# A change to a kernel

A Trainium2 kernel in raw Bass. Each change is traced through the code before it is run; then its result is given, and at the end why.

## The inputs

From the reference program:

~~~python
D_MODEL = 1024
BATCH = 1
SEQ = 512
DEPTH = 2
CTX_LEN = 256
GRID_W = 64
N_MIXERS = 2
N_A_LAYERS = (DEPTH + N_MIXERS - 1) // N_MIXERS
N_B_LAYERS = DEPTH // N_MIXERS
DN_HEADS = 8
DN_HEAD_DIM = D_MODEL // DN_HEADS
DN_INNER = DN_HEADS * DN_HEAD_DIM
DN_CONV = 5
DN_CHUNK = 64
DN_PROJ = 4 * DN_INNER + 4 * DN_HEADS
DA_HEADS = 8
DA_HEAD_DIM = D_MODEL // (2 * DA_HEADS)
DA_INNER = 2 * DA_HEADS * DA_HEAD_DIM
DA_QBLOCK = 128
ROPE_BASE = 10000.0
PEER_HEADS = 8
PEER_NKEYS = 128
PEER_NEXPERTS = PEER_NKEYS * PEER_NKEYS
PEER_DKEY = 256
PEER_TOPK = 16
PEER_TOKBLOCK = 128
PEER_V_SCALE = 0.5
ADA_SCALE = 0.5
EPS = 1e-6
kernel_name = 'hybrid_deltanet_diffattn_peer_dit'
~~~

The reference program's inputs, by name, type and shape:

~~~text
x: float32 [1, 512, 1024]
c: float32 [1, 1024]
ctx: float32 [1, 256, 1024]
c_ctx: float32 [1024]
ada_w: float32 [2, 1024, 6144]
ada_b: float32 [2, 6144]
norm1_g: float32 [2, 1024]
norm2_g: float32 [2, 1024]
dn_w_in: float32 [1, 1024, 4128]
dn_conv: float32 [1, 5, 3072]
dn_a_log: float32 [1, 2, 8]
dn_dt_bias: float32 [1, 2, 8]
dn_norm_g: float32 [1, 128]
dn_w_out: float32 [1, 1024, 1024]
da_w_qkv: float32 [1, 1024, 3072]
da_q_norm_g: float32 [1, 64]
da_k_norm_g: float32 [1, 64]
da_lambda: float32 [1, 4, 64]
da_subln_g: float32 [1, 128]
da_w_out: float32 [1, 1024, 1024]
peer_wq: float32 [2, 1024, 2048]
peer_keys: float32 [2, 8, 2, 128, 128]
peer_u: float32 [2, 16384, 1024]
peer_v: float32 [2, 16384, 1024]
~~~

## The kernel

This version passes the check below. Parts that the changes do not touch are left out, as marked.

~~~python
from contextlib import ExitStack
import math
import numpy as np
import concourse.bass as bass
from concourse import mybir
F32 = mybir.dt.float32
F32R = mybir.dt.float32r
U32 = mybir.dt.uint32
ALU = mybir.AluOpType
ACT = mybir.ActivationFunctionType
AX = mybir.AxisListType
ds = bass.ds
D = 1024
KC = D // 128
CTX, LAT = 256, 512
# ... lines 16 to 26 left out
O_ADA, O_DN, O_DNOUT, O_WQ0, O_U0, O_V0, O_QKV, O_DAOUT, O_WQ1, O_U1, O_V1, O_END = (
    0, 12, 16, 17, 19, 35, 51, 54, 55, 57, 73, 89)
ADA = 8 * O_DN
# ... lines 30 to 33 left out
def const_table():
# ... lines 35 to 46 left out
    where, at, cols = {}, 0, []
# ... lines 48 to 58 left out
def backbone(nc, io, where):
    with ExitStack() as ctx:
        sems = {}
        def sem(name):
            if name not in sems:
                sems[name] = ctx.enter_context(nc.semaphore(name))
            return sems[name]
        NCONST = max(where.values()) + 128
        spot = [1152]
        def here():
            return spot[0]
        def at(name, shape, dt=F32, place=None):
            words = int(np.prod(shape[1:]))
            if place is None:
                place = spot[0]
                spot[0] += 4 * words
            return nc.alloc_sbuf_tensor_at(name, shape, dt, offset=place)
        const = at("const", [128, NCONST])
        def C(name):
            return const[:, where[name]:where[name] + 128]
        raw = at("raw", [128, 4, KC, 128])
        wH = at("weight_high", [128, 2, KC, 128], F32R)
# ... lines 81 to 86 stand in the diff
        mod = at("mod", [128, 96, 2])
        gates = at("gates", [128, 6, NCH, 16])
        small = at("small", [128, 512])
        PROD0 = 16 * T
        arena0 = here()
        prodH = at("prod_high", [128, 2, 4, T], F32R, place=arena0 + 4 * PROD0)
        prodL = at("prod_low", [128, 2, 4, T], F32R, place=arena0 + 4 * (PROD0 + 8 * T))
        ARENA = 34 * T + 8
        arena = at("arena", [128, ARENA])
        assert here() <= 229368
        lin = ctx.enter_context(nc.psum_tensor("lin", [128, 4, 512], F32))
        aux = ctx.enter_context(nc.psum_tensor("aux", [128, 4, 512], F32))
# ... lines 99 to 104 left out
        cond = params[:, 0:16].rearrange("p (k c) -> p k c", c=2)
# ... lines 106 to 115 left out
        def Rg(a, w):
            assert a + w <= ARENA
            return arena[:, a:a + w]
        qkvT = Rg(0, 24 * T).rearrange("p (t n) -> p t n", n=T)
        zT = Rg(24 * T, 8 * T).rearrange("p (t n) -> p t n", n=T)
# ... lines 121 to 126 stand in the diff
        hflat = hT[:, :, :].rearrange("p k n -> p (k n)")
        xp = [hflat[:, b * XPW:(b + 1) * XPW] for b in range(2)]
        co = [hflat[:, (2 + b) * XPW:(3 + b) * XPW] for b in range(2)]
        sq = [hflat[:, 4 * XPW + b * T:4 * XPW + (b + 1) * T] for b in range(2)]
        rt = [xp[b][:, 0:T] for b in range(2)]
        sq2 = [Rg(b * T, T) for b in range(2)]
        rt2 = [Rg((2 + b) * T, T) for b in range(2)]
        beta, g_, negG, negE, kdf, dec = (gates[:, n, :, :] for n in range(6))
        blocks = [Rg(SCR + 512 * n, 512) for n in range(2)] + \
                 [x[:, 512 * n:512 * n + 512] for x in (low, hflat) for n in range(KC * T // 512)]
# ... lines 137 to 139 left out
        (kts, vts, gby, vt, egq, Em, eb, AT, Tm, Um, dl) = ([blk[2 * n + d] for d in range(2)] for n in range(11))
        state = [blk[22 + n] for n in range(4)]
        pqT = Rg(0, 16 * T).rearrange("p (m n) -> p m n", n=T)
# ... lines 143 to 147 left out
        cand = Rg(X0, 2048).rearrange("p (m n) -> p m n", n=256)
        sc = Rg(Y0, 2048).rearrange("p (m n) -> p m n", n=128)
        cand2 = Rg(Y0, 2048).rearrange("p (m n) -> p m n", n=256)
        eq = Rg(Y0, 2048)
        sp_ = [Rg(S0 + 128 * n, 128) for n in range(16)]
        tv = Rg(S0, 256).rearrange("p (m n) -> p m n", n=16)
        ti = Rg(S0 + 256, 256).bitcast(U32).rearrange("p (m n) -> p m n", n=16)
        tf = Rg(S0 + 512, 256).rearrange("p (m n) -> p m n", n=16)
# ... lines 156 to 159 left out
        chosen = [sp_[12], sp_[13], sp_[14]]
        gsum = sp_[15]
        idx = Rg(S0 + 2048, 3 * T).rearrange("p (k n) -> p k n", n=T)
        gl = [Rg(S0 + 2048 + (3 + b) * T, T) for b in range(2)]
# ... lines 164 to 171 stand in the diff
        hb = [Rg((32 + b) * T, T) for b in range(2)]
        qT = Rg(0, 8 * T).rearrange("p (c n) -> p c n", n=T)
        kT = Rg(8 * T, 8 * T).rearrange("p (c n) -> p c n", n=T)
        vtok = Rg(16 * T, 8 * T).rearrange("p (c n) -> p c n", n=D)
        A0 = 24 * T
        qst = Rg(A0, D).rearrange("p (c n) -> p c n", n=128)
        pr = [[Rg(A0 + D + (2 * b + c) * T, T) for c in range(2)] for b in range(2)]
        wtt = [Rg(A0 + D + 4 * T, T).rearrange("p (c n) -> p c n", n=128)] * 2
        lamv = Rg(A0 + D + 5 * T, 256).rearrange("p (a b n) -> p a b n", a=2, b=2)
        rope = Rg(A0 + D + 5 * T + 256, 2 * LAT).rearrange("p (a n) -> p a n", a=2)
        rtmp = [[Rg(A0 + D + (2 * b + c) * T, LAT) for c in range(2)] for b in range(2)]
        assert A0 + D + 5 * T + 256 + 2 * LAT <= ARENA
        sqa, rta = [pr[0][0], pr[0][1]], [pr[1][0], pr[1][1]]
        w_ready = [sem(f"weight_ready{i}") for i in range(8)]
        tile_done, lin_free = sem("tile_done"), sem("lin_free")
        raw_used, w_high, v_half = sem("raw_used"), sem("weight_high"), sem("v_half")
# ... lines 188 to 191 left out
        class Steps:
            def __init__(self, eng, name):
                self.eng, self.sem, self.n = eng, sem(name), 0
# ... lines 195 to 197 left out
            def wait(self):
                self.eng.wait_ge(self.sem, self.n)
# ... lines 200 to 202 left out
            def restart(self):
                self.eng.sem_clear(self.sem)
                self.n = 0
        def heads4(x):
# ... lines 207 to 226 stand in the diff
                sp.wait_ge(sem("h_done"), H_END)
                sp.dma_start(io["out"], hT[:, :, CTX:T]).then_inc(sem("out_done"), 16)
                sp.wait_ge(sem("out_done"), 16)
        @block.tensor
# ... lines 231 to 237 stand in the diff
                nc.tensor.matmul(out, w(wH), a(aL, prodL), start=False, stop=False)
                return nc.tensor.matmul(out, w(wL), a(aH, prodH), start=False, stop=stop)
            def lin_octet(o, off, segs=ALL, more=None):
                def tile(i):
                    pe.wait_ge(lin_free, o * 8 + (i + 1 + off))
                    for k, (a, w) in enumerate(segs):
                        for kc in range(KC):
                            last = parts(lin[:, 2 * (i % 2) + k, 0:w], lambda x: x[:, i % 2, kc, :],
                                         lambda x, _: x[:, kc, a:a + w], kc == 0, kc == KC - 1)
                    return last
# ... lines 248 to 254 stand in the diff
                for kc in range(KC):
                    pe.wait_ge(sem("norm_sq"), 8 * q + kc + 1)
                    for k, (a, w) in enumerate(segs):
                        last = nc.tensor.matmul(aux[:, k, 0:w], C("mean1024"), nT[:, kc, a:a + w],
                                                start=kc == 0, stop=kc == KC - 1)
                last.then_inc(sem("norm_sum"), 1)
            def peer(L, segs):
                o_wq, o_u, o_v, nt, u0, off = peer_shape(L)
                pe.wait_ge(sem("norm_done"), 16 * (2 * L + 2))
                with pe.Fori(o_wq, o_wq + 2) as o:
                    lin_octet(o, off, segs)
                pe.wait_ge(sem("keys_ready"), 16 * (L + 1))
                with pe.Fori(0, nt) as n:
                    pe.wait_ge(sem("tk_query"), n + (u0 + 1))
                    for m in range(16):
                        last = nc.tensor.matmul(aux[:, m // 4, 128 * (m % 4):128 * (m % 4) + 128], qs[:, m, :],
# ... lines 271 to 274 left out
                    for k in range(3):
                        last = nc.tensor.transpose(aux[:, 0, 128 * k:128 * k + 128], chosen[k], C("ident"))
# ... lines 277 to 280 left out
                with pe.Fori(0, 8) as n:
                    def quads(i):
                        for q in range(nt * i // 2, nt * (i + 1) // 2):
                            pe.wait_ge(sem("gb_hot"), n * (4 * nt) + (q0 + q + 1))
# ... lines 285 to 292 stand in the diff
                    return
                with pe.Fori(o_u + nt + 8, o_v) as o:
                    lin_octet(o, off, segs)
# ... lines 296 to 302 stand in the diff
                            pe.wait_ge(lin_free, o * 16 + (2 * i + s + 1 + offv))
                            for k, (a, w) in enumerate(segs):
                                for c in range(4):
                                    last = parts(lin[:, 2 * s + k, 0:w], lambda x: x[:, i % 2, 4 * s + c, :],
                                                 lambda _, x: x[:, i // 4, c, a:a + w], c == 0, c == 3)
                            last.then_inc(tile_done if s else v_half, 1)
            def head_norm(base, iters, ones, segs, sq=sq):
                with pe.Fori(0, iters) as n:
                    for b in range(2):
                        pe.wait_ge(sem("hn_sq"), n * 2 + (base + b + 1))
                        pe.wait_ge(sem("hn_root"), n * 2 + (base + b + 1))
                        for k, (a, w) in enumerate(segs):
                            last = nc.tensor.matmul(aux[:, 2 * b + k, 0:w], ones, sq[b][:, a:a + w],
# ... lines 316 to 330 stand in the diff
            pe.wait_ge(sem("norm_done"), 16)
            pe.wait_ge(sem("wab_ready"), 16)
            for t in range(NCH):
                for kc in range(KC):
                    for k, x in enumerate((aL, aH)):
                        last = nc.tensor.matmul(aux[:, 2, 32 * t:32 * t + 32],
                                                x[:, kc, 128 * t:128 * t + 128].bitcast(F32), wab[:, kc, :],
                                                start=kc + k == 0, stop=kc + k == KC)
            last.then_inc(sem("gate_sum"), 1)
            with pe.Fori(O_DN, O_DN + 4) as o:
# ... lines 341 to 344 left out
            for d in range(2):
                nc.tensor.matmul(aux[:, 3, 0:96].rearrange("p (c n) -> p c n", n=16)[:, :, 8 * d:8 * d + 8],
                                 C(f"until{d}"), g_[:, :, 8 * d:8 * d + 8], start=True, stop=True)
            nc.tensor.matmul(aux[:, 3, 128:224], C("ones"), g_.rearrange("p c n -> p (c n)"),
                             start=True, stop=True).then_inc(sem("gate_tot"), 1)
            pe.wait_ge(sem("gates_done"), 1)
            head_norm(0, 8, C("ones"), ALL)
            if STOP <= 2:
                return
            P = [[lin[:, 2 * d + k, :].rearrange("p (h n) -> p h n", n=128) for k in range(2)] for d in range(2)]
            def each(out, lhs, rhs, start=True, stop=True, op=None):
# ... lines 356 to 361 stand in the diff
                    def bank(d, k):
                        pe.wait_ge(sem(f"bank_read{d}{k}"), n * (2 * USES[k]) + hg * USES[k] + use[d][k] + DB(k))
                        use[d][k] += 1
                        return P[d][k]
                    def full(d, k, last):
                        last.then_inc(sem(f"bank_full{d}{k}"), 1)
                    for d in range(2):
                        pe.wait_ge(sem(f"staged{d}"), n * 4 + 2 * hg + 1)
                        full(d, 0, each(bank(d, 0), lambda h: gby[d][:, h, :], lambda h: C(f"until{d}")))
                    for d in range(2):
                        pe.wait_ge(sem(f"staged{d}"), n * 4 + 2 * hg + 2)
                        full(d, 1, each(bank(d, 1), lambda h: kts[d][:, h, :], lambda h: kts[d][:, h, :]))
                    for d in range(2):
                        out = bank(d, 0)
                        for h in range(4):
                            last = nc.tensor.transpose(out[:, h, :], vts[d][:, h, :], C("ident"))
                        full(d, 0, last)
                    for d in range(2):
                        full(d, 1, each(bank(d, 1), lambda h: kts[d][:, h, :],
                                        lambda h: qkvT[:, 4 * hg + h, ds(chunk[d] * 128, 128)]))
                    for d in range(2):
                        full(d, 0, each(bank(d, 0), lambda h: AT[d][:, h, :], lambda h: C("ident")))
                    for lv in range(1, 7):
                        for d in range(2):
                            pe.wait_ge(sem(f"inverse{d}"), n * 14 + 7 * hg + lv + 0)
                            full(d, 0, each(bank(d, 0), lambda h: AT[d][:, h, :], lambda h: Tm[d][:, h, :]))
# ... lines 388 to 395 stand in the diff
                        pe.wait_ge(sem(f"state_ready{d}"), n * 2 + hg + 1)
                        full(d, 1, each(bank(d, 1), lambda h: kts[d][:, h, :], lambda h: state[2 * hg + d][:, h, :]))
                    for d in range(2):
                        out = bank(d, 0)
                        for h in range(4):
                            last = nc.tensor.transpose(out[:, h, :], kts[d][:, h, :], C("ident"))
                        full(d, 0, last)
                    for d in range(2):
                        pe.wait_ge(sem(f"inverse{d}"), n * 14 + 7 * hg + 7)
                        out = bank(d, 1)
                        full(d, 1, each(out, lambda h: Um[d][:, h, :], lambda h: eb[d][:, h, :]))
                    for d in range(2):
                        pe.wait_ge(sem(f"q_decayed{d}"), n * 2 + hg + 1)
                        out0, out1 = bank(d, 0), bank(d, 1)
                        for h in range(4):
                            nc.tensor.matmul(out0[:, h, :], state[2 * hg + d][:, h, :], egq[d][:, h, :],
# ... lines 412 to 457 left out
            with pe.Fori(0, LAT // 128) as n:
# ... lines 459 to 468 left out
                for h in range(8):
# ... lines 470 to 473 left out
                    for j in range(NCH):
                        last = nc.tensor.transpose(lin[:, j // 3, (j % 3) * 128:(j % 3) * 128 + 128],
                                                   pr[h % 2][0][:, 128 * j:128 * j + 128], C("ident"))
# ... lines 477 to 479 left out
                    for j in range(NCH):
                        last = nc.tensor.matmul(lin[:, 2, 0:128], vtok[:, j, 128 * h:128 * h + 128], wtt[h % 2][:, j, :],
                                                start=j == 0, stop=j == NCH - 1)
                    last.then_inc(sem("at_out"), 1)
            head_norm(40, 4, C("mean128"), ONLY_LAT, sqa)
# ... lines 485 to 487 left out
                return
            norm(3, ONLY_LAT)
            peer(1, ONLY_LAT)
        @block.scalar
# ... lines 492 to 498 stand in the diff
                if ahead:
                    high(o, i + 2)
            def norm(q, segs, h_count):
                t0 = segs[0][0]
                if h_count:
                    act.wait_ge(sem("h_done"), h_count)
                for kc in range(KC):
                    nc.scalar.activation(nT[:, kc, t0:T], hT[:, kc, t0:T], ACT.Square).then_inc(sem("norm_sq"), 1)
                act.wait_ge(sem("norm_sum"), q + 1)
                for k, (a, w) in enumerate(segs):
                    last = nc.scalar.activation(nrt[:, a:a + w], aux[:, k, 0:w], ACT.Ln, bias=eps)
                step(last)
                nc.scalar.activation(nrt[:, t0:T], nrt[:, t0:T], ACT.Exp, scale=-0.5).then_inc(sem("norm_root"), 1)
                for kc in range(KC):
                    act.wait_ge(sem("norm_scaled"), 8 * q + kc + 1)
# ... lines 514 to 525 left out
            def peer(L, segs):
                o_wq, o_u, o_v, nt, u0, off = peer_shape(L)
                t0 = segs[0][0]
                act.dma_start(keys, io["keys"][L]).then_inc(sem("keys_ready"), 16)
                copy_octets(o_wq, 2, lambda m, i: pqT[:, ds(m * 8 + i, 1), :], segs)
                act.wait_ge(lin_free, 8 * (o_wq + 2) + off + 2)
                def gelu(u, i):
                    o = u + o_u
                    used(o, i)
                    act.wait_ge(sem(f"h_stored{i % 2}"), u * 64 + 16 * (64 * L + i // 2 + 1))
                    for k, (a, w) in enumerate(segs):
                        last = nc.scalar.activation(gl[i % 2][:, a:a + w], lin[:, 2 * (i % 2) + k, 0:w], ACT.Gelu)
                    last.then_inc(lin_free, 1)
                    act.wait_ge(lin_free, o * 8 + (i + 3 + off))
                    act.dma_start(gelu_dram[ds(u * 8 + i, 1), :, t0:T].rearrange("o p n -> (o p) n"),
                                  gl[i % 2][:, t0:T]).then_inc(sem(f"h_stored{i % 2}"), 16)
                with act.Fori(0, nt) as n:
                    step.restart()
                    nc.scalar.copy(qs, pqT[:, :, ds(n * 128 + t0, 128)]).then_inc(sem("tk_query"), 1)
# ... lines 545 to 556 left out
                act.sem_inc(sem("idx_ready"), 1)
# ... lines 558 to 560 left out
                with act.Fori(0, 8) as n:
                    for i in range(8):
                        gelu(n + nt, i)
                        for q in range(nt * i // 2, nt * (i + 1) // 2):
                            m, b = q // 4, q // 4 % 2
                            if q % 4 == 0:
                                act.wait_ge(sem(f"gb_stored{b}"), n * (8 * nt) + 16 * (4 * u0 + m // 2 + 1))
                            act.wait_ge(sem("gb_sum"), n * (4 * nt) + (q0 + q + 5))
                            out = stage[b].rearrange("p (g t c) -> p t g c", g=NG, c=8)
                            nc.scalar.copy(out[:, 4 * (q % 4):4 * (q % 4) + 4, :, :],
                                           aux[:, q % 4, :].rearrange("p (t g c) -> p t g c", t=4, c=8))\
                                .then_inc(sem("gb_kept"), 1)
                            if q % 4 == 3:
                                act.wait_ge(sem("gb_kept"), n * (4 * nt) + (q0 + q + 5))
                                act.dma_start(gate_dram[:, :, ds(n * (128 * nt) + (8 * TB * m + 8 * t0), 8 * TB)]
                                              .rearrange("g p x -> p g x"),
# ... lines 577 to 588 stand in the diff
                        .then_inc(sem(f"gg_ready{b}"), 16)
                def load_gelu(c, b):
                    act.dma_start(hb[b][:, t0:T], gelu_dram[ds(c, 1), :, t0:T].rearrange("o p n -> (o p) n"))\
                        .then_inc(sem(f"hb_ready{b}"), 16)
                def product(c, i, ahead):
                    act.wait_ge(sem("p_mul"), c + (128 * L + 1))
                    nc.scalar.copy(prodH[:, i // 4, i % 4, t0:T], hb[i % 2][:, t0:T]).then_inc(sem("p_high"), 1)
                    if ahead:
                        act.wait_ge(sem("p_done"), c + (128 * L + 1))
                        load_gelu(c + 2, i % 2)
                def v_octet(v, b, last=2):
                    o = v + o_v
                    for i in range(8):
                        if last or i < 4:
                            act.wait_ge(tile_done, o * 8 + (4 * (i // 4) - ADA))
                            product(v * 8 + (i + 4), (i + 4) % 8, last or i < 2)
                        if i == 3 and last == 2:
                            load_gates(v + 2, b)
                        used(o, i, L == 0 or last or i < 6)
                load_gates(0, 0)
# ... lines 609 to 616 stand in the diff
                v_octet(14, 0, 1)
                v_octet(15, 1, 0)
            def head_norm(base, iters, src, segs, e, sq=sq, rt=rt, split=False):
                t0 = segs[0][0]
                with act.Fori(0, iters) as n:
# ... lines 622 to 627 left out
                    for b in range(2):
                        act.wait_ge(sem("hn_sum"), n * 2 + (base + b + 3))
                        act.wait_ge(sem("hn_out"), n * 2 + (base + b + 1))
                        for k, (a, w) in enumerate(segs):
                            last = nc.scalar.activation(rt[b][:, a:a + w], aux[:, 2 * b + k, 0:w], ACT.Ln, bias=e)
                        step.mark(last)
                    step.wait()
# ... lines 635 to 640 stand in the diff
            for x in ("at_exp", "at_turned", "at_kept", "at_used"):
                act.sem_inc(sem(x), 1)
            act.sem_inc(sem("gb_kept"), 4)
            act.sem_inc(sem("gb_sum"), 4)
            for b in range(2):
                act.sem_inc(sem(f"gb_stored{b}"), 16)
                act.sem_inc(sem(f"h_stored{b}"), 16)
            for x in ("bank_read00", "bank_read01", "bank_read10", "bank_read11"):
# ... lines 649 to 654 stand in the diff
            for i in range(2):
                high(O_DN, i)
            norm(0, ALL, 0)
            act.wait_ge(sem("pads_ready"), 1)
            with act.Fori(0, 3) as n:
                def silu(i):
                    b = i % 2
                    act.wait_ge(sem("conv_done"), n * 8 + (i + 3))
                    nc.scalar.activation(qkvT[:, ds(n * 8 + i, 1), 0:CTX], co[b][:, 0:CTX].unsqueeze(1), ACT.Silu)
                    nc.scalar.activation(qkvT[:, ds(n * 8 + i, 1), CTX:T], co[b][:, CTX + 4:T + 4].unsqueeze(1), ACT.Silu)\
                        .then_inc(sem("silu_done"), 1)
                for i in range(8):
                    b = i % 2
                    used(n + O_DN, i)
                    act.wait_ge(sem("conv_done"), n * 8 + (i + 1))
                    nc.scalar.copy(xp[b][:, 2:2 + CTX], lin[:, 2 * b, 0:CTX])
                    nc.scalar.copy(xp[b][:, 6 + CTX:6 + T], lin[:, 2 * b + 1, :]).then_inc(lin_free, 1)
# ... lines 672 to 674 left out
            for i in range(8):
                used(O_DN + 3, i)
                nc.scalar.activation(zT[:, i, 0:CTX], lin[:, 2 * (i % 2), 0:CTX], ACT.Silu)
                nc.scalar.activation(zT[:, i, CTX:T], lin[:, 2 * (i % 2) + 1, :], ACT.Silu).then_inc(lin_free, 1)
# ... lines 679 to 716 left out
            act.dma_start(hT[:, :, :], io["x"]).then_inc(sem("x_ready"), 16)
# ... lines 718 to 729 left out
            act.dma_start(rope, io["rope"]).then_inc(sem("rope_ready"), 16)
            act.dma_start(lamv.rearrange("p a b n -> p (a b n)"), io["lambdas"]).then_inc(sem("lambdas_ready"), 16)
# ... lines 732 to 772 left out
        def _(pool):
            step = Steps(pool, "pool_step")
            def low_parts(o0, o1):
                with pool.Fori(o0, o1) as o:
                    for i in range(8):
                        pool.wait_ge(w_high, o * 8 + (i + 1 - ADA))
                        nc.gpsimd.tensor_tensor(wL[:, i % 2, :, :], raw[:, i % 4, :, :], wH[:, i % 2, :, :].bitcast(F32),
                                                ALU.subtract).then_inc(raw_used, 1)
# ... lines 781 to 811 left out
            with pool.Fori(0, LAT // 128) as n:
                pool.wait_ge(sem("rope_done"), 18)
                pool.wait_ge(sem("at_used"), n + 1)
                nc.gpsimd.tensor_copy(qst, qT[:, :, ds(n * 128 + CTX, 128)]).then_inc(sem("at_query"), 1)
            low_parts(O_DAOUT, O_END)
        @block.vector
        def _(dve):
            step = Steps(dve, "dve_step")
            V = nc.vector
            def norm(q, segs):
# ... lines 822 to 828 left out
                for kc in range(KC):
                    for k, (a, w) in enumerate(segs):
                        c = 0 if a == CTX else 1
                        dve.wait_ge(sem("norm_high"), 16 * q + 2 * kc + 1 + (k if len(segs) > 1 else 1))
# ... lines 833 to 836 left out
            def head_norm(base, iters, src, segs, gain, gate=None, rt=rt, sq=sq, split=False):
                t0 = segs[0][0]
                with dve.Fori(0, iters) as n:
                    step.restart()
                    for b in range(2):
# ... lines 842 to 844 left out
                        ins = V.scalar_tensor_tensor(out, x, gain(b), rt[b][:, t0:T], ALU.mult, ALU.mult)
                        if gate:
                            step(ins)
                            ins = V.tensor_tensor(out, out, gate(n, b)[:, t0:T], ALU.mult)
                        if split:
                            step(ins)
                            high, low = (x[:, ds(n * 2 + b, 1), t0:T].rearrange("p o n -> p (o n)") for x in (aH, aL))
                            step(V.tensor_copy(high, sq[b][:, t0:T]))
# ... lines 853 to 859 stand in the diff
            dve.wait_ge(sem("ada_read"), 1)
            for q in range(4):
                a = 48 * (q // 2) + 24 * (q % 2) + 8
                ins = V.scalar_tensor_tensor(gsc[:, q, :, :], mod[:, a:a + 8, :], 1.0, cols(norm_g[:, 8 * q:8 * q + 8], 2),
                                             ALU.add, ALU.mult)
                step(ins)
            dve.sem_inc(sem("mod_ready"), 1)
            norm(0, ALL)
            with dve.Fori(0, 3) as n:
                step.restart()
                for i in range(8):
# ... lines 871 to 873 left out
                    w = [conv_w[:, ds(n * 40 + (5 * i + k), 1)] for k in range(5)]
                    W = T + 4
                    step(V.tensor_scalar(co[b][:, 0:W], xp[b][:, 0:W], w[0], None, ALU.mult))
                    for k in range(1, 5):
                        ins = V.scalar_tensor_tensor(co[b][:, 0:W], xp[b][:, k:k + W], w[k], co[b][:, 0:W],
# ... lines 879 to 900 left out
            V.tensor_scalar(negE, negE, -1.0, None, ALU.mult).then_inc(sem("gates_done"), 1)
# ... lines 902 to 906 left out
            TT = V.tensor_tensor
            dve.wait_ge(sem("state_zero"), 4)
            dve.wait_ge(sem("o_zero"), 1)
            for d in range(2):
                dve.sem_inc(sem(f"state_ready{d}"), 1)
            def delta(n, chunk):
                step.restart()
                for hg in range(2):
                    use = [[0, 0], [0, 0]]
                    def full(d, k):
                        use[d][k] += 1
                        dve.wait_ge(sem(f"bank_full{d}{k}"), n * (2 * USES[k]) + hg * USES[k] + use[d][k])
                        return P[d][k]
                    def read(d, k, ins):
                        ins.then_inc(sem(f"bank_read{d}{k}"), 1)
                    def gate(x, d):
# ... lines 923 to 927 left out
                    for d in range(2):
                        use[d][0] += 1
                        dve.wait_ge(sem(f"pair_decay{d}"), n * 2 + hg + 1)
                        step(TT(Em[d], Em[d], heads4(C(f"until{d}")), ALU.mult))
                        step(TT(eb[d], Em[d], gate(beta, d), ALU.mult))
                        step(TT(AT[d], full(d, 1), eb[d], ALU.mult))
                        dve.sem_inc(sem(f"bank_read{d}1"), 1)
                        step(TT(Um[d], AT[d], heads4(C(f"level{1 - d}_0")), ALU.mult))
                        step(TT(Um[d], heads4(C("ident")), Um[d], ALU.subtract))
                    for d in range(2):
                        read(d, 1, TT(Em[d], full(d, 1), Em[d], ALU.mult))
                    for d in range(2):
                        step(TT(Tm[d], full(d, 0), heads4(C(f"level{d}_0")), ALU.mult))
                        dve.sem_inc(sem(f"bank_read{d}0"), 1)
                        TT(Tm[d], heads4(C("ident")), Tm[d], ALU.subtract).then_inc(sem(f"inverse{d}"), 1)
                    for lv in range(1, 7):
                        for d in range(2):
                            read(d, 0, TT(gby[d], full(d, 0), heads4(C(f"level{d}_{lv}")), ALU.mult))
# ... lines 946 to 954 stand in the diff
                        step(TT(eb[d], full(d, 1), gate(negE, d), ALU.mult))
                        read(d, 1, TT(eb[d], eb[d], vt[d], ALU.add))
                    for d in range(2):
                        read(d, 0, TT(kts[d], full(d, 0), gate(kdf, d), ALU.mult))
                    for d in range(2):
                        read(d, 1, TT(dl[d], full(d, 1), gate(beta, d), ALU.mult))
                        st = state[2 * hg + d]
                        step(TT(vts[d], st, gate(dec, d), ALU.mult))
                    for d in range(2):
                        o = oT[:, 4 * hg:4 * hg + 4, ds(chunk[d] * 128, 128)]
                        x = full(d, 0)
                        read(d, 0, TT(o, x, o, ALU.add))
                        x = full(d, 1)
                        step(TT(state[2 * hg + d], x, vts[d], ALU.add))
                        dve.sem_inc(sem(f"bank_read{d}1"), 1)
                        dve.sem_inc(sem(f"state_ready{d}"), 1)
# ... lines 971 to 977 left out
            dve.sem_inc(sem("delta_done"), 1)
# ... lines 979 to 983 left out
            def residual(o, segs, gate_at):
                for i in range(8):
                    dve.wait_ge(tile_done, 8 * o + i + 1 - ADA)
                    for k, (a, w) in enumerate(segs):
                        c = 0 if a == CTX else 1
                        ins = V.scalar_tensor_tensor(hT[:, i, a:a + w], lin[:, 2 * (i % 2) + k, 0:w],
                                                     mod[:, gate_at + i, c:c + 1], hT[:, i, a:a + w], ALU.mult, ALU.add)
                    step(ins)
                    dve.sem_inc(lin_free, 1)
                dve.sem_inc(sem("h_done"), 1)
            dve.wait_ge(sem("x_ready"), 32)
# ... lines 995 to 997 left out
            def peer(L, segs):
                o_wq, o_u, o_v, nt, u0, off = peer_shape(L)
                t0 = segs[0][0]
                with dve.Fori(0, nt) as n:
# ... lines 1002 to 1037 left out
                    TT(gate3, best, best[:, :, 0:1].to_broadcast([128, 8, 16]), ALU.subtract).then_inc(sem("tk_shifted"), 1)
# ... lines 1039 to 1047 left out
                    for k in range(2):
                        step(TT(eq3, cols(posf[k], 16), C("iota")[:, 0:16].unsqueeze(1).to_broadcast([128, 128, 16]),
                                ALU.is_equal))
                        pick = tf.rearrange("p (h s) a -> p h s a", s=2)[:, :, k, :]
                        step(TT(eq.rearrange("p (h m a) -> p h m a", h=8, a=16), eq.rearrange("p (h m a) -> p h m a", h=8, a=16),
                                pick.unsqueeze(2).to_broadcast([128, 8, 16, 16]), ALU.mult))
# ... lines 1054 to 1057 left out
                    TT(gate3, gate3, cols(gsum[:, 0:8], 16), ALU.mult).then_inc(sem("tk_chosen"), 1)
                step.restart()
                if STOP <= 5:
                    return
                q0 = 32 * u0
# ... lines 1063 to 1076 stand in the diff
                if STOP <= 6:
                    return
                def multiply(v4, i, b):
                    dve.wait_ge(sem(f"hb_ready{i % 2}"), v4 * 64 + 16 * (64 * L + i // 2 + 1))
                    TT(hb[i % 2][:, t0:T], hb[i % 2][:, t0:T], ggate[b][:, t0:T, i % 8], ALU.mult)\
                        .then_inc(sem("p_mul"), 1)
                def low_part(v4, i):
                    dve.wait_ge(sem("p_high"), v4 * 8 + (128 * L + i + 1))
                    place = (slice(None), i // 4 % 2, i % 4, slice(t0, T))
                    TT(prodL[place], hb[i % 2][:, t0:T], prodH[place].bitcast(F32), ALU.subtract)\
                        .then_inc(sem("p_done"), 1)
                offv = LINV1 if L else LINV0
# ... lines 1089 to 1097 left out
                def v_octet(v, b, g, last=False):
                    o = v + o_v
                    for i in range(8):
                        if i == 4 and not last:
                            dve.wait_ge(sem(f"gg_ready{1 - b}"), g * 16 + 16 * (8 * L + 1))
# ... lines 1103 to 1105 left out
                        dve.wait_ge(v_half, o * 8 + (i + 1 + 128 * L - 8 * o_v))
                        gather(o, i, 0)
                        if new:
                            low_part(v, i + 4)
                        dve.wait_ge(tile_done, o * 8 + (i + 1 - ADA))
                        gather(o, i, 1)
                dve.wait_ge(sem("gg_ready0"), 16 * (8 * L + 1))
# ... lines 1113 to 1118 stand in the diff
                v_octet(14, 0, 7)
                v_octet(15, 1, 8, True)
                dve.wait_ge(lin_free, 16 * (o_v + 16) + offv + 2)
                dve.sem_inc(sem("h_done"), 1)
# ... lines 1123 to 1128 left out
            step(TT(lamv[:, :, 0, :], lamv[:, :, 0, :], lamv[:, :, 1, :], ALU.mult))
            V.reduce_sum(lam[:, 0:2], lamv[:, :, 0, :], AX.X).then_inc(sem("lam_sums"), 1)
            dve.wait_ge(sem("lam_exp"), 1)
            step(TT(lam[:, 2:3], lam[:, 0:1], lam[:, 1:2], ALU.subtract))
# ... lines 1133 to 1140 left out
            with dve.Fori(0, 8) as n:
                step.restart()
                for b in range(2):
# ... lines 1144 to 1147 left out
                    TT(x, rtmp[b][0], rtmp[b][1], ALU.add).then_inc(sem("rope_done"), 1)
            step.restart()
            with dve.Fori(0, LAT // 128) as n:
                step.restart()
                def maxima(h):
# ... lines 1153 to 1157 left out
                    V.tensor_scalar(m[:, 2:4], m[:, 0:2], -1.0, None, ALU.mult).then_inc(sem("at_max"), 1)
                maxima(0)
                for h in range(8):
# ... lines 1161 to 1170 left out
                    V.tensor_copy(oT[:, h, ds(n * 128 + CTX, 128)], lin[:, 2, 0:128]).then_inc(sem("at_kept"), 1)
                dve.sem_inc(sem("at_used"), 1)
# ... lines 1173 to 1182 left out
LAST_OCTET = O_END
def DB(k):
    return 1
def kernel(**inputs):
# ... lines 1187 to 1197 left out
    parts = [tiles(f["ada_w"][0]), tiles(f["ada_w"][1]), tiles(f["dn_w_in"][0][:, :4 * D]), tiles(f["dn_w_out"][0]),
             tiles(f["peer_wq"][0]), *experts(f["peer_u"][0], f["peer_v"][0]),
             tiles(f["da_w_qkv"][0]), tiles(f["da_w_out"][0]), tiles(f["peer_wq"][1]),
             *experts(f["peer_u"][1], f["peer_v"][1])]
    weights = np.concatenate(parts, 0)
# ... lines 1203 to 1224 left out
    io = {k: nc.dram_tensor(f"in_{k}", v.shape, F32, kind="ExternalInput").ap() for k, v in arrays.items()}
    io["out"] = nc.dram_tensor("out_0", (128, KC, LAT), F32, kind="ExternalOutput").ap()
# ... lines 1227 to 1230 left out
~~~

## The check

Each version is built for the chip and then run in the instruction-level simulator with its race detector on. The run must end, and the outputs must be finite and agree with the reference within bounds. A version can fail by a data race, a semaphore race, a deadlock, NaN or inf, wrong values, a read of memory that it has not written, or a refusal by the build. The simulator fills memory that was never written with NaN and refuses most reads of bytes that still belong to an earlier tile.

## Change 1, to the kernel above

~~~diff
--- before.py
+++ after.py
@@ -81,6 +81,7 @@
         wL = at("weight_low", [128, 2, KC, 128], F32R)
         hT = at("hT", [128, KC, T])
         oT = at("oT", [128, KC, T], place=here())
+        ada_rows = at("ada_rows", [128, 12 * D], place=here())
         aH = at("act_high", [128, KC, T], F32R)
         low = at("low_scratch", [128, KC * T], place=here())
         aL = at("act_low", [128, KC, T], F32R)
@@ -121,6 +122,8 @@
         nT = Rg(0, 8 * T).rearrange("p (k n) -> p k n", n=T)
         SCR = 32 * T
         XPW = T + 8
+        ada_w = [Rg(8192 * b, 8192).rearrange("p (t k n) -> p t k n", t=8, k=KC) for b in range(3)]
+        ada_sum = [x[0:2, 2 * b:2 * b + 2, :] for x, b in ((aux, 0), (aux, 1), (lin, 0))]
         wab = Rg(SCR, 32 * KC).rearrange("p (k n) -> p k n", k=KC)
         gtmp = Rg(SCR + 32 * KC, 4 * 96)
         nrt = Rg(SCR + 32 * KC + 4 * 96, T)
@@ -164,8 +167,9 @@
         TB = 16
         stage = [Rg(b * 128 * TB, 128 * TB) for b in range(2)]
         GB = 2 * 128 * TB
-        hot = [Rg(GB + 2048 * n, 2048).rearrange("p (m n) -> p m n", n=128) for n in range(2)]
-        bidx = Rg(GB + 4096, 3 * 96).rearrange("p (k n) -> p k n", k=3)
+        hot = [at(f"hot{n}", [128, 16, 128], F32R, place=arena0 + 4 * (GB + 2048 * n)) for n in range(3)]
+        bidx = Rg(GB + 3 * 2048, 4 * 96).rearrange("p (k n) -> p k n", k=4)
+        bhigh = at("gate_high", [128, 96], F32R, place=arena0 + 4 * (GB + 3 * 2048 + 4 * 96))
         gate_dram = nc.dram_tensor("gate_matrix", (NG, 128, T * 8), F32).ap()
         gelu_dram = nc.dram_tensor("gelu", (128, 128, T), F32).ap()
         ggate = [Rg(8 * b * T, 8 * T).rearrange("p (n c) -> p n c", c=8) for b in range(2)]
@@ -207,20 +211,32 @@
             return x.unsqueeze(1).to_broadcast([128, 4, 128])
         def cols(x, n=128):
             return x.unsqueeze(2).to_broadcast([128, x.shape[1], n])
+        def half(x, lv, odd):
+            if len(x.shape) == 3:
+                return x.rearrange("p h (m two b) -> p (h m) two b", two=2, b=1 << lv)[:, :, odd, :]
+            return x.rearrange("p (m two b) -> p m two b", two=2, b=1 << lv)[:, :, odd, :]
+        def ada_loads(eng, first):
+            for o in range(first, O_DN, 2):
+                if o >= 3:
+                    eng.wait_ge(sem("ada_used"), o - 2)
+                eng.dma_start(ada_w[o % 3].rearrange("p t k n -> p t (k n)"),
+                              io["weights"][8 * o:8 * o + 8].rearrange("t p k n -> p t (k n)"))\
+                    .then_inc(sem(f"ada_ready{o % 3}"), 16)
         block = ctx.enter_context(nc.Block())
         @block.sync
         def _(sp):
             sp.dma_start(params, io["params"]).then_inc(sem("params_ready"), 16)
             sp.dma_start(const[:, :], io["const"]).then_inc(sem("const_ready"), 16)
+            ada_loads(sp, 0)
+            sp.dma_start(hT[:, :, :], io["x"]).then_inc(sem("x_ready"), 16)
+            sp.dma_start(wab, io["w_ab"]).then_inc(sem("wab_ready"), 16)
             for i in range(8):
                 if i >= 4:
                     sp.wait_ge(raw_used, i - 3)
-                sp.dma_start(raw[:, i % 4, :, :], io["weights"][i]).then_inc(w_ready[i], 16)
-            sp.dma_start(hT[:, :, :], io["x"]).then_inc(sem("x_ready"), 16)
-            sp.dma_start(wab, io["w_ab"]).then_inc(sem("wab_ready"), 16)
-            with sp.Fori(1, LAST_OCTET) as o:
+                sp.dma_start(raw[:, i % 4, :, :], io["weights"][ADA + i]).then_inc(w_ready[i], 16)
+            with sp.Fori(O_DN + 1, LAST_OCTET) as o:
                 for i in range(8):
-                    sp.wait_ge(raw_used, o * 8 + (i - 3))
+                    sp.wait_ge(raw_used, o * 8 + (i - 3 - ADA))
                     sp.dma_start(raw[:, i % 4, :, :], io["weights"][ds(o * 8 + i, 1), :, :, :].rearrange("o p k n -> (o p) k n"))\
                         .then_inc(w_ready[i], 16)
             if STOP > 50:
@@ -231,7 +247,7 @@
         def _(pe):
             def octet(o, tile):
                 for i in range(8):
-                    pe.wait_ge(raw_used, o * 8 + (i + 1))
+                    pe.wait_ge(raw_used, o * 8 + (i + 1 - ADA))
                     tile(i).then_inc(tile_done, 1)
             def parts(out, w, a, start, stop):
                 nc.tensor.matmul(out, w(wH), a(aH, prodH), start=start, stop=False)
@@ -248,7 +264,7 @@
                 if more is None:
                     return octet(o, tile)
                 for i in range(8):
-                    pe.wait_ge(raw_used, o * 8 + (i + 1))
+                    pe.wait_ge(raw_used, o * 8 + (i + 1 - ADA))
                     tile(i).then_inc(tile_done, 1)
                     more(i)
             def norm(q, segs):
@@ -285,8 +301,9 @@
                             pe.wait_ge(sem("gb_kept"), n * (4 * nt) + (q0 + q + 1))
                             for t in range(4):
                                 k = 4 * (q % 4) + t
-                                last = nc.tensor.matmul(aux[:, q % 4, 128 * t:128 * t + 128], hot[0][:, k, :],
-                                                        hot[1][:, k, :], start=True, stop=True)
+                                for j in (1, 2):
+                                    last = nc.tensor.matmul(aux[:, q % 4, 128 * t:128 * t + 128], hot[0][:, k, :],
+                                                            hot[j][:, k, :], start=j == 1, stop=j == 2)
                             last.then_inc(sem("gb_sum"), 1)
                     lin_octet(n + (o_u + nt), off, segs, quads)
                 if STOP <= 6:
@@ -296,7 +313,7 @@
                 offv = LINV1 if L else LINV0
                 with pe.Fori(o_v, o_v + 16) as o:
                     for i in range(8):
-                        pe.wait_ge(raw_used, o * 8 + (i + 1))
+                        pe.wait_ge(raw_used, o * 8 + (i + 1 - ADA))
                         if i % 4 == 0:
                             pe.wait_ge(sem("p_done"), o * 8 + (i + 4 + 128 * L - 8 * o_v))
                         for s in range(2):
@@ -316,15 +333,21 @@
                                                     start=True, stop=True)
                         last.then_inc(sem("hn_sum"), 1)
             pe.wait_ge(sem("cond_ready"), 1)
-            with pe.Fori(O_ADA, O_DN) as o:
-                def ada(i):
-                    for kc in range(KC):
-                        last = nc.tensor.matmul(aux[:, 0, ds(o * 16 + 2 * i, 2)], raw[:, i % 4, kc, :],
-                                                cond[:, kc, :], start=kc == 0, stop=kc == KC - 1)
-                    return last
-                for i in range(8):
-                    pe.wait_ge(w_ready[i], o * 16 + 16)
-                    ada(i).then_inc(raw_used, 1)
+            with pe.Fori(0, O_DN // 3) as n:
+                for b in range(3):
+                    pe.wait_ge(sem(f"ada_ready{b}"), n * 16 + 16)
+                    pe.wait_ge(sem("ada_row"), n * 3 + (b + 1))
+                    for k in range(2):
+                        for kc in range(KC):
+                            last = nc.tensor.matmul(ada_sum[b][:, k, :], cond[:, kc, :], ada_w[b][:, 4 * k:4 * k + 4, kc, :],
+                                                    start=kc == 0, stop=kc == KC - 1)
+                    last.then_inc(sem("ada_used"), 1)
+            pe.wait_ge(sem("const_ready"), 16)
+            pe.wait_ge(sem("ada_row"), 3 + O_DN)
+            for i in range(ADA):
+                last = nc.tensor.transpose(aux[:, 0, 2 * i:2 * i + 2], ada_rows[0:2, 128 * i:128 * i + 128],
+                                           C("ident")[0:2, 0:2])
+            last.then_inc(sem("ada_turned"), 1)
             pe.wait_ge(sem("ada_read"), 1)
             pe.wait_ge(sem("const_ready"), 16)
             norm(0, ALL)
@@ -356,6 +379,11 @@
                 for h in range(4):
                     last = nc.tensor.matmul(out[:, h, :], lhs(h), rhs(h), start=start, stop=stop)
                 return last
+            def each_half(out, lhs, rhs, lv, odd):
+                for h in range(4):
+                    last = nc.tensor.matmul(half(out[:, h, :], lv, odd), lhs[:, h, :], half(rhs[:, h, :], lv, odd),
+                                            start=True, stop=True)
+                return last
             def delta(n, chunk):
                 for hg in range(2):
                     use = [[0, 0], [0, 0]]
@@ -388,8 +416,8 @@
                         for d in range(2):
                             out1, out0 = bank(d, 1), bank(d, 0)
                             if lv < 6:
-                                full(d, 1, each(out1, lambda h: Um[d][:, h, :], lambda h: gby[d][:, h, :]))
-                            full(d, 0, each(out0, lambda h: gby[d][:, h, :], lambda h: Um[d][:, h, :]))
+                                full(d, 1, each_half(out1, Um[d], gby[d], lv, d))
+                            full(d, 0, each_half(out0, gby[d], Um[d], lv, 1 - d))
                             if lv == 6:
                                 use[d][1] -= 1
                     for d in range(2):
@@ -492,7 +520,7 @@
         def _(act):
             step = Steps(act, "act_step")
             def high(o, i):
-                act.wait_ge(w_ready[i % 8], o * 16 + (16 + 16 * (i // 8)))
+                act.wait_ge(w_ready[i % 8], o * 16 + (16 + 16 * (i // 8) - 16 * O_DN))
                 nc.scalar.copy(wH[:, i % 2, :, :], raw[:, i % 4, :, :]).then_inc(w_high, 1)
             def used(o, i, ahead=True):
                 act.wait_ge(tile_done, o * 8 + (i + 1 - ADA))
@@ -577,12 +605,8 @@
                                               stage[b].rearrange("p (g x) -> p g x", g=NG)).then_inc(sem(f"gb_stored{b}"), 16)
                 if STOP <= 6:
                     return
-                with act.Fori(nt + 8, 16) as u:
-                    for i in range(8):
-                        gelu(u, i)
                 for b in range(2):
                     act.wait_ge(sem(f"gb_stored{b}"), 16 * (4 * (u0 + nt) + 1))
-                    act.wait_ge(sem(f"h_stored{b}"), 16 * (64 * (L + 1) + 1))
                 def load_gates(g, b):
                     act.dma_start(ggate[b][:, t0:T, :].rearrange("p n c -> p (n c)"),
                                   gate_dram[ds(g, 1), :, 8 * t0:8 * T].rearrange("o p x -> (o p) x"))\
@@ -609,8 +633,17 @@
                 load_gates(1, 1)
                 load_gelu(0, 0)
                 load_gelu(1, 1)
+                with act.Fori(nt + 8, 15) as u:
+                    for i in range(8):
+                        gelu(u, i)
                 for i in range(4):
                     product(i, i, True)
+                    gelu(15, i)
+                for i in range(4, 8):
+                    gelu(15, i)
+                act.sem_inc(sem("u_read"), 1)
+                for b in range(2):
+                    act.wait_ge(sem(f"h_stored{b}"), 16 * (64 * (L + 1) + 1))
                 with act.Fori(0, 7) as n:
                     for b in range(2):
                         v_octet(n * 2 + b, b)
@@ -635,6 +668,7 @@
                     for b in range(2):
                         nc.scalar.activation(rt[b][:, t0:T], rt[b][:, t0:T], ACT.Exp, scale=-0.5).then_inc(sem("hn_root"), 1)
             act.sem_inc(lin_free, 2)
+            act.sem_inc(sem("ada_row"), 3)
             for x in ("conv_done", "silu_done", "hn_sum", "hn_root", "hn_out"):
                 act.sem_inc(sem(x), 2)
             act.sem_inc(sem("rope_done"), 2)
@@ -649,6 +683,7 @@
                 act.sem_inc(sem(x), 1)
             act.wait_ge(sem("params_ready"), 16)
             nc.scalar.activation(cond, cond, ACT.Silu).then_inc(sem("cond_ready"), 1)
+            ada_loads(act, 1)
             act.wait_ge(sem("x_ready"), 16)
             act.wait_ge(sem("eps_ready"), 1)
             act.wait_ge(sem("mod_ready"), 1)
@@ -853,7 +888,11 @@
                             ins = V.tensor_tensor(low, sq[b][:, t0:T], high.bitcast(F32), ALU.subtract)
                         ins.then_inc(sem("hn_out"), 1)
                 step.restart()
-            dve.wait_ge(raw_used, ADA)
+            for o in range(O_DN):
+                dve.wait_ge(sem("ada_used"), o + 1)
+                V.tensor_copy(ada_rows[0:2, 1024 * o:1024 * o + 1024].rearrange("p (k n) -> p k n", k=2), ada_sum[o % 3])\
+                    .then_inc(sem("ada_row"), 1)
+            dve.wait_ge(sem("ada_turned"), 1)
             dve.wait_ge(sem("params_ready"), 16)
             V.tensor_tensor(mod[:, :, :], aux[:, 0, 0:192].rearrange("p (t c) -> p t c", c=2), cols(ada_b, 2),
                             ALU.add).then_inc(sem("ada_read"), 1)
@@ -946,9 +985,11 @@
                         for d in range(2):
                             if lv < 6:
                                 x = full(d, 1)
-                                read(d, 1, TT(Tm[d], Tm[d], x, ALU.subtract))
+                                t = half(Tm[d], lv, d)
+                                read(d, 1, TT(t, t, half(x, lv, d), ALU.subtract))
                             x = full(d, 0)
-                            step(TT(Um[d], Um[d], x, ALU.subtract))
+                            t = half(Um[d], lv, 1 - d)
+                            step(TT(t, t, half(x, lv, 1 - d), ALU.subtract))
                             dve.sem_inc(sem(f"bank_read{d}0"), 1)
                             dve.sem_inc(sem(f"inverse{d}"), 1)
                     for d in range(2):
@@ -1063,14 +1104,18 @@
                 dve.wait_ge(sem("idx_ready"), L + 1)
                 with dve.Fori(0, 8) as n:
                     step.restart()
-                    step(V.tensor_copy(bidx[:, :, 0:16 * nt], idx[:, :, ds(n * (16 * nt), 16 * nt)]))
+                    NT = 16 * nt
+                    step(V.tensor_copy(bidx[:, 0:3, 0:NT], idx[:, :, ds(n * NT, NT)]))
+                    step(V.tensor_copy(bhigh[:, 0:NT], bidx[:, 2, 0:NT]))
+                    step(TT(bidx[:, 3, 0:NT], bidx[:, 2, 0:NT], bhigh[:, 0:NT].bitcast(F32), ALU.subtract))
                     for q in range(4 * nt):
                         dve.wait_ge(sem("gb_sum"), n * (4 * nt) + (q0 + q + 1))
                         for t in range(4):
                             k, c = 4 * (q % 4) + t, 4 * q + t
                             V.tensor_scalar(hot[0][:, k, :], C("iota"), bidx[:, 0, c:c + 1], None, ALU.is_equal)
-                            last = V.tensor_scalar(hot[1][:, k, :], C("iota"), bidx[:, 1, c:c + 1],
-                                                   bidx[:, 2, c:c + 1], ALU.is_equal, ALU.mult)
+                            for j, gate in ((1, bhigh[:, c:c + 1].bitcast(F32)), (2, bidx[:, 3, c:c + 1])):
+                                last = V.tensor_scalar(hot[j][:, k, :], C("iota"), bidx[:, 1, c:c + 1], gate,
+                                                       ALU.is_equal, ALU.mult)
                         last.then_inc(sem("gb_hot"), 1)
                     dve.wait_ge(sem("gb_hot"), n * (4 * nt) + (q0 + 4 * nt))
                 step.restart()
@@ -1113,6 +1158,7 @@
                 for i in range(4):
                     multiply(0, i, 0)
                     low_part(0, i)
+                dve.wait_ge(sem("u_read"), L + 1)
                 with dve.Fori(0, 7) as n:
                     v_octet(n * 2, 0, n)
                     v_octet(n * 2 + 1, 1, n + 1)
~~~

### Trace

1. Hunks in order.
   - `ada_rows` [128, 12288] is placed at `here()`, over `aH` and `aL`.
   - `ada_w` (three arena slots) and `ada_sum` (PSUM) appear.
   - `hot` becomes three F32R tensors; `bidx` has 4 rows; `bhigh` is new.
   - Helpers `half` and `ada_loads` appear.
   - The sync queue loads ada weights, x and wab, then raw from tile `ADA`. Every printed `raw_used` wait loses `ADA`.
   - Gate matmuls become a high/low pair.
   - PE's ada loop becomes row sums plus 96 transposes.
   - `each_half` enters `delta`; `high` subtracts `16 * O_DN`.
   - In `peer` on ACT, the last U octets move behind `load_gates`/`load_gelu`, with `u_read`. `ada_row` is seeded with 3.
   - DVE copies the ada rows, updates halves in `delta`, builds `bhigh`, and waits on `u_read`.

2. Placement of the ada buffers. T = 768. Three slots of 8192 words end at 24576 = 32*T. `wab` starts at `SCR = 32 * T`, so its DMA touches no slot. `ada_rows` has 12288 words; `aH` and `aL` have 6144 each and follow one another, so it ends exactly with `aL`. The printed writers there come after `mod_ready`/`ada_read`. The early memsets on Pool are in left-out lines.

3. Slot reuse. Load o uses slot o % 3 and for o >= 3 waits `ada_used >= o - 2`. For o = 3 that is 1, so octet 0 was read. For o = 4 it is 2, octet 1. For o = 11 it is 9, octet 8, the last holder of slot 2. Sync issues even o, ACT odd o, and both raise `ada_ready{o % 3}`. Could the two queues mix their 16s? Load 3 starts only after PE finished octet 0, which waited `ada_ready0 >= 16`, so one load per semaphore is in flight. That obeys the Trainium skill's DMA page, where only the full 16 means the data has landed.

4. Ada handshake. `ada_row` starts at 3. PE for n = 0 waits 1, 2, 3; for n = 1, b = 0 it waits 4, DVE's first copy. The last trip waits 12, meaning nine copies, so octet 8 has left lin banks 0-1. The transposes wait 15, all twelve. Octet b = 0 owns aux banks 0-1, b = 1 aux 2-3, b = 2 lin 0-1; no copy shares a bank with a running group. ACT gives `cond_ready` before its `ada_loads`, so PE can start and no cycle forms.

5. Ada values and shapes. Moving operand `ada_w[b][:, 4k:4k+4, kc, :]` has 512 columns and stationary `cond[:, kc, :]` has 2, giving [2, 512], one full fp32 bank. Could the builder object to an output of [2, 512] against a [128, 4, 128] operand? The counts agree at 512 and the element order is the same; the Trainium skill sets only the 512-column bound. Some builder risk stays. Column 1024*o + 128*t + n is tile i = 8o+t, and transpose i reads 128*i. Output [128, 2] at 2i matches the `(t c)` read of `aux[:, 0, 0:192]`. Each transpose writes its own columns and accumulates nothing, so a `first_mm` clear of the bank's bits costs no data.

6. `ada_turned` precedes the DVE read and `ada_read` precedes PE's norm in aux. ACT writes nT only after `mod_ready`, and all ada matmuls lie behind that.

7. Weight counts. With ada gone from `raw_used`, the first eight raw loads are tiles 96..103. For o = 13, sync waits 104 + i - 3 - 96 = 5 + i: tile 8+i needs the release of tile 4+i, correct. `high(12, 0)` waits 192 + 16 - 192 = 16, and i = 8 waits 32. PE at o = 12 waits i + 1. Pool's low parts already used `- ADA` through `w_high`. Printed octet loops all moved together.

8. Delta halves. With d = 0, `AT` is masked by `until0`, upper; `level0` picks lower blocks, odd rows and even columns, because `Tm` is taken from AT's transpose. So gby has only even column blocks. Um^T gby, with Um block diagonal, also has even columns only: index 0 = d. gby^T Um has odd columns only: 1 - d. For d = 1 the picture mirrors. The dropped halves are therefore zero updates. lv = 1 uses b = 2 and lv = 6 b = 64, consistent with level 0 at b = 1, though the level table itself is left out.

9. Stale PSUM halves: does anyone read them? DVE reads `half(x, lv, d)` and `half(x, lv, 1 - d)`, the same halves PE wrote. The head stride 128 equals m*2b, so `(h m)` merges. Four heads each start a one-matmul group on disjoint columns of a bank, which keeps data.

10. Gate build. `hot` spans words 4096..10240, `bidx` to 10624, `bhigh` to 10720, below 12288 and clear of `stage` (0..4096). `bidx` copy, `bhigh` and the residue are each wrapped in `step`. Both pointer scalars are F32 through the bitcast, as the same-dtype rule for pointer scalars asks. Both matmul operands are F32R, written as F32R by DVE; high plus low restores the gate. `gb_hot` sits on the last of 12 ops in DVE's FIFO; `gb_sum` frees all three hot slots. The end-of-octet `gb_hot` wait covers rewriting `bhigh`.

11. Moved U octets. The removed wait `h_stored` stood before `load_gelu(0..1)`. Are gelu_dram chunks 0..5 stored by then? Each `gelu` waits for the previous store of its `gl` buffer, e.g. u*64 + 16*(64L + i//2 + 1) including the seed of 16. By u = nt + 7, i = 7, every chunk up to 8u + 5 has landed; nt + 7 is at least 7. The loads of chunks 0..5 are covered. Later chunks come after the full waits at 16*(64(L+1)+1).

12. `load_gates` keeps its `gb_stored` waits, so hot and stage are dead when ggate (0..16T) lands.

13. Does `gl` collide with early products? `product(0..3)` writes words 16T..20T, `low_part(0..3)` 24T..28T, and hb is 32T..34T. `gl` starts at S0 + 2048 + 3T, and S0's value is in the left-out lines, so no collision is shown. Slots 4..7 of prodL are written only after `u_read`.

14. Ordering at the end: PE's V tiles wait for `lin_free` from the gelus and for `p_done` >= 4 + 128L, supplied by DVE before `u_read`. DVE waits `u_read >= L + 1`, given after gelu(15, 7). ACT in its early products waits only for `p_mul` and `p_done`, from DVE work preceding that wait. No cycle; DVE's gather increments of `lin_free` come after ACT's.

15. Forecast: no fault follows from the printed lines. The riskiest new access is the early `load_gelu` of stored chunks, closed by `act.wait_ge(sem(f"h_stored{i % 2}"), ...)` in `gelu`; the unseen S0 and the matmul shape mismatch keep some doubt. A pass is expected.

Verdict before the run: it passes the check (chance of passing: 77 in 100).

### Result

The version passed the check.

## Why change 1 passed

A near version failed with a semaphore race:

~~~text
SemaphoreRace: DVE (I-16215) increments semaphore 109:lin_free from 186 to 187 and is not ordered after Activation (I-18458)'s wait for it >= 186, which can be met by Activation (I-11054) (incremented it to 186) and also by this update: on hardware the wait may pass after either.
~~~

From that version to this one (the hunks that bear on the fault; 5 others are left out):

~~~diff
--- before.py
+++ after.py
@@ -625,9 +634,13 @@
                 load_gelu(0, 0)
                 load_gelu(1, 1)
+                with act.Fori(nt + 8, 15) as u:
+                    for i in range(8):
+                        gelu(u, i)
                 for i in range(4):
                     product(i, i, True)
-                with act.Fori(nt + 8, 16) as u:
-                    for i in range(8):
-                        gelu(u, i)
+                    gelu(15, i)
+                for i in range(4, 8):
+                    gelu(15, i)
+                act.sem_inc(sem("u_read"), 1)
                 for b in range(2):
                     act.wait_ge(sem(f"h_stored{b}"), 16 * (64 * (L + 1) + 1))
@@ -1141,4 +1159,5 @@
                     multiply(0, i, 0)
                     low_part(0, i)
+                dve.wait_ge(sem("u_read"), L + 1)
                 with dve.Fori(0, 7) as n:
                     v_octet(n * 2, 0, n)
~~~

The riskiest place is `lin_free`, which two engines raise at the change from U tiles to V tiles. `gelu` raises it on ACT, then waits `act.wait_ge(lin_free, o * 8 + (i + 3 + off))` so that its store starts after its own Gelu has completed. DVE's gathers raise the same semaphore.

In the near version `gelu(15, 7)` had moved after the early products, and nothing ordered DVE's first gather behind that wait. The message names the pair: ACT's wait for 186, ACT's increment to 186, DVE's step from 186 to 187. The number fits layer 0: octets 12 to 34 are 23, giving 184 tiles, plus the seed of 2. So 186 is the last U tile.

A first V tile needs only an earlier bank pair free, so likely (`offv` is unprinted) DVE could gather before ACT's last increment, and the store could then leave early; not run.

Here `act.sem_inc(sem("u_read"), 1)` stands after `gelu(15, 7)` and its wait, and `dve.wait_ge(sem("u_read"), L + 1)` stands before the first `v_octet`. The rule comes from the message: an increment that can also meet a wait must be ordered after that wait or after the increments that the wait counted.

On a chip. No chip run of this version is shown, and a pass in the simulator leaves that open.

The trace in hindsight. The forecast was right. Step 14 came nearest: it quotes `u_read` and says DVE's increments come after ACT's, but uses it against a cycle and never asks whether a gather can meet `gelu`'s own wait. Step 15 names "the early `load_gelu`" as riskiest; step 11's count for it holds, since chunks 0 to 5 are stored.

Step 1 is false in "Every printed `raw_used` wait loses `ADA`": `sp.wait_ge(raw_used, i - 3)` is unchanged and `dve.wait_ge(raw_used, ADA)` is removed.

The pass settles step 5's doubt about [2, 512] against [128, 4, 128] for the build and simulator. Step 13 rested on the unprinted `S0`, step 8 on the unprinted level table; neither broke in this run.

To carry over. When work on one engine is moved past the point where a second engine starts raising the same semaphore, check every wait by which the first engine confirms its own increment: the second engine's first increment must be ordered after that wait or after the increments that the wait counted.
